# A change to a kernel

A Trainium2 kernel in Tile for eight cores. Each change is traced through the code before it is run; then its result is given, and at the end why.

## The inputs

From the reference program:

~~~python
D_MODEL = 1024
BATCH = 1
SEQ = 512
DEPTH = 1
MEM_LEN = 256
EPS = 1e-6
SSD_HEADS = 16
SSD_HEAD_DIM = 64
SSD_WIDTH = SSD_HEADS * SSD_HEAD_DIM
SSD_GROUPS = 4
SSD_STATE = 128
CONV_WIDTH = 4
SSD_CHUNK = 128
CONV_CH = SSD_WIDTH + 2 * SSD_GROUPS * SSD_STATE
DA_HEADS = 8
DA_HEAD_DIM = 64
DA_V_DIM = 2 * DA_HEAD_DIM
DA_WIDTH = DA_HEADS * DA_V_DIM
Q_BLOCK = 128
NUM_BUCKETS = 32
MAX_DISTANCE = 128
IN_SIZES = (SSD_WIDTH, CONV_CH, SSD_HEADS, DA_WIDTH, DA_WIDTH, DA_WIDTH)
IN_WIDTH = SSD_WIDTH + CONV_CH + SSD_HEADS + 3 * DA_WIDTH
MIX_WIDTH = SSD_WIDTH + DA_WIDTH
CROSS_HEADS = 4
CROSS_HEAD_DIM = D_MODEL // CROSS_HEADS
D_FF = 2816
kernel_name = 'hymba_ssd_diffattn_macaron_layer'
~~~

The reference program's inputs, by name, type and shape, before any split over the cores:

~~~text
x: bfloat16 [1, 512, 1024]
mem: bfloat16 [1, 256, 1024]
norm_ffn1_w: bfloat16 [1, 1024]
ffn1_w_in: bfloat16 [1, 1024, 5632]
ffn1_w_out: bfloat16 [1, 2816, 1024]
norm_mix_w: bfloat16 [1, 1024]
w_in_mix: bfloat16 [1, 1024, 6160]
conv_w: bfloat16 [1, 4, 2048]
conv_b: bfloat16 [1, 2048]
dt_bias: bfloat16 [1, 16]
a_log: bfloat16 [1, 16]
d_skip: bfloat16 [1, 16]
ssd_norm_w: bfloat16 [1, 1024]
lambda_q1: bfloat16 [1, 64]
lambda_k1: bfloat16 [1, 64]
lambda_q2: bfloat16 [1, 64]
lambda_k2: bfloat16 [1, 64]
subln_w: bfloat16 [1, 128]
rel_bias: bfloat16 [32, 8]
w_out_mix: bfloat16 [1, 2048, 1024]
norm_cross_w: bfloat16 [1, 1024]
norm_mem_w: bfloat16 [1, 1024]
w_cq: bfloat16 [1, 1024, 1024]
w_ck: bfloat16 [1, 1024, 1024]
w_cv: bfloat16 [1, 1024, 1024]
w_co: bfloat16 [1, 1024, 1024]
norm_ffn2_w: bfloat16 [1, 1024]
ffn2_w_in: bfloat16 [1, 1024, 5632]
ffn2_w_out: bfloat16 [1, 2816, 1024]
norm_final_w: bfloat16 [1024]
~~~

## The kernel

This version passes the check below.

~~~python
import math
import numpy as np
import concourse.bass as bass
from concourse import mybir
BF = mybir.dt.bfloat16
HF = mybir.dt.float16
F32 = mybir.dt.float32
I32 = mybir.dt.int32
AF = mybir.ActivationFunctionType
AL = mybir.AluOpType
AX = mybir.AxisListType
EPS = 1e-6
LAMBDA_INIT = 0.8 - 0.6 * math.exp(-0.0)
ALL8 = ("core_a", "core_b", "hbm")
NEG = -1.0e30
def input_shard_spec():
    return {
        "ffn1_w_out": (None, ALL8, None),
        "ffn2_w_out": (None, ALL8, None),
        "w_cq": (None, None, ("core_a", "core_b")),
        "w_ck": (None, None, ("core_a", "core_b")),
        "w_cv": (None, None, ALL8),
        "w_co": (None, ALL8, None),
        "rel_bias": (None, ALL8),
        "dt_bias": (None, ALL8),
        "a_log": (None, ALL8),
        "d_skip": (None, ALL8),
        "ssd_norm_w": (None, ALL8),
    }
def _const_table():
    t = np.zeros((128, 4 * 128 + 512 + 8 * 8), dtype=np.float32)
    r = np.arange(128)
    t[:, 0:128] = np.eye(128)
    t[:, 128:256] = np.eye(128)[::-1]
    t[:, 256:384] = (r[:, None] <= r[None, :])
    t[:, 384:512] = np.where(r[:, None] > r[None, :], NEG, 0.0)
    n = 511 - np.arange(512)
    nf = np.maximum(n, 1).astype(np.float32)
    large = 16 + (np.log(nf / np.float32(16)) / np.float32(math.log(8.0)) * np.float32(16)).astype(np.int32)
    bucket = np.where(n < 16, n, np.minimum(large, 31))
    t[bucket, 512 + np.arange(512)] = 1.0
    return t
def _pair_table():
    c = np.arange(8)
    return (c[:, None] // 2 == c[None, :] // 2).astype(np.float32)
def kernel(tc, ins, outs):
    import ml_dtypes
    nc = tc.nc
    out = outs[0]
    V, S, G, T = nc.vector, nc.scalar, nc.gpsimd, nc.tensor
    GROUPS = [list(range(8))]
    ctab = nc.inline_tensor(_const_table().astype(ml_dtypes.bfloat16), name="ctab")
    ptab = nc.inline_tensor(_pair_table(), name="ptab")
    brow_d = nc.dram_tensor("bias_row", [640], BF)
    with (
        tc.sbuf_pool(name="cst", bufs=1) as cp,
        tc.sbuf_pool(name="tmp", bufs=2) as tp,
        tc.psum_pool(name="ps", bufs=8) as pp,
    ):
        def ps():
            return pp.tile([128, 512], F32, name="ps", tag="ps")
        def psb():
            return pp.tile([128, 1024], HF, name="psb", tag="ps")
        def keep(shape, dt, name):
            return cp.tile(shape, dt, name=name)
        def tmp(shape, dt, name, bufs=None):
            return tp.tile(shape, dt, name=name, tag=name, **({} if bufs is None else {"bufs": bufs}))
        D = nc.sync.dma_start
        x_in = ins["x"][0]
        xh = [cp.tile([128, 2, 1024], BF, name=f"x{h}", tag="rows", bufs=2) for h in range(2)]
        ct = keep([128, 1088], BF, "ct")
        nc.scalar.dma_start(out=ct[:, 0:1024], in_=ctab[:, 0:1024])
        D(out=xh[0][:], in_=x_in[0:256, :].rearrange("(c p) d -> p c d", p=128))
        pid = nc.sync.partition_id()
        def nvec(name):
            t = keep([128, 8], BF, "v_" + name)
            nc.scalar.dma_start(out=t[:], in_=(ins[name][0] if len(ins[name].shape) == 2 else ins[name][:]).rearrange("(p k) -> p k", p=128))
            return t
        nw = {n: nvec(n) for n in ("norm_ffn1_w", "norm_mix_w", "norm_cross_w", "norm_mem_w", "norm_ffn2_w", "norm_final_w")}
        def kp(ap):
            return ap.rearrange("(p k) c -> p k c", p=128)
        def load_win(name):
            g = cp.tile([128, 8, 352], BF, name=name + "_g", tag="win_g")
            u = cp.tile([128, 8, 352], BF, name=name + "_u", tag="win_u")
            src = kp(ins[name][0])
            for k0 in (0, 4):
                D(out=g[:, k0:k0 + 4, :], in_=src[:, k0:k0 + 4, bass.ds(pid * 352, 352)])
                D(out=u[:, k0:k0 + 4, :], in_=src[:, k0:k0 + 4, bass.ds(pid * 352 + 2816, 352)])
            return g, u
        def load_wout(name):
            w = cp.tile([128, 3, 1024], BF, name=name, tag="wout")
            src = ins[name][0]
            D(out=w[:, 0:2, :], in_=src[0:256, :].rearrange("(j p) c -> p j c", p=128))
            D(out=w[0:96, 2, :], in_=src[256:352, :])
            return w
        w1 = load_win("ffn1_w_in")
        D(out=xh[1][:], in_=x_in[256:512, :].rearrange("(c p) d -> p c d", p=128))
        w1o = load_wout("ffn1_w_out")
        xr = keep([32, 2, 1024], BF, "xr")
        for h in range(2):
            for j in range(2):
                D(out=xr[16 * j:16 * j + 16, h, :], in_=x_in[bass.ds(pid * 16 + (256 * h + 128 * j), 16), :])
        wm = kp(ins["w_in_mix"][0])
        pair = pid // 2
        wT = keep([128, 8, 5, 128], BF, "wT")
        for i, off in ((1, 1024 + 1024 + pair * 128), (2, 1024 + 1536 + pair * 128), (0, 1024 + pid * 128)):
            D(out=wT[:, :, i, :], in_=wm[:, :, bass.ds(off, 128)])
        wZ = keep([128, 8, 258], BF, "wZ")
        D(out=wZ[:, :, 256:258], in_=wm[:, :, bass.ds(3072 + pid * 2, 2)])
        D(out=wZ[:, :, 0:128], in_=wm[:, :, bass.ds(pid * 128, 128)])
        D(out=wZ[:, :, 128:256], in_=wm[:, :, bass.ds(3088 + 2048 + pid * 128, 128)])
        for i, off in ((3, 3088 + pid * 128), (4, 3088 + 1024 + pid * 128)):
            D(out=wT[:, :, i, :], in_=wm[:, :, bass.ds(off, 128)])
        wmo = keep([128, 2, 1024], BF, "wmo")
        for i in range(2):
            D(out=wmo[:, i, :], in_=ins["w_out_mix"][0][bass.ds(pid * 128 + 1024 * i, 128), :])
        mem = cp.tile([128, 2, 1024], BF, name="mem", tag="rows", bufs=2)
        D(out=mem[:], in_=ins["mem"][0].rearrange("(c p) d -> p c d", p=128))
        wcq = keep([128, 8, 256], BF, "wcq")
        wck = keep([128, 8, 256], BF, "wck")
        wcv = keep([128, 8, 128], BF, "wcv")
        wco = keep([128, 1024], BF, "wco")
        D(out=wck[:], in_=kp(ins["w_ck"][0]))
        D(out=wcv[:], in_=kp(ins["w_cv"][0]))
        D(out=wcq[:], in_=kp(ins["w_cq"][0]))
        D(out=wco[:], in_=ins["w_co"][0])
        w2 = load_win("ffn2_w_in")
        w2o = load_wout("ffn2_w_out")
        pa = nc.scalar.partition_id()
        pra = pa // 2
        DS = nc.scalar.dma_start
        crow = keep([12, 128], BF, "crow")
        brow = keep([1, 3, 128], BF, "brow")
        for i, off in enumerate((pa * 128, 1024 + pra * 128, 1536 + pra * 128)):
            DS(out=crow[4 * i:4 * i + 4, :], in_=ins["conv_w"][0][:, bass.ds(off, 128)])
            DS(out=brow[:, i, :], in_=ins["conv_b"][0:1, bass.ds(off, 128)])
        dtb = keep([128, 2], BF, "dtb")
        alog = keep([128, 2], BF, "alog")
        dsk = keep([128, 2], BF, "dsk")
        for t, n in ((dtb, "dt_bias"), (alog, "a_log"), (dsk, "d_skip")):
            DS(out=t[:], in_=ins[n][0:1, :].broadcast_to([128, 2]))
        snw = keep([128, 1], BF, "snw")
        DS(out=snw[:], in_=ins["ssd_norm_w"][0].rearrange("(p o) -> p o", o=1))
        slw = keep([128, 1], BF, "slw")
        DS(out=slw[:], in_=ins["subln_w"][0].rearrange("(p o) -> p o", o=1))
        rb = keep([32, 1], BF, "rb")
        DS(out=rb[:], in_=ins["rel_bias"][:, :])
        lq = keep([128, 4, 64], BF, "lq")
        for i, n in enumerate(("lambda_q1", "lambda_k1", "lambda_q2", "lambda_k2")):
            DS(out=lq[:, i, :], in_=ins[n][0:1, :].broadcast_to([128, 64]))
        pm = keep([128, 8], F32, "pm")
        DS(out=pm[:], in_=ptab[bass.ds(pa, 1), :].broadcast_to([128, 8]))
        ident = ct[:, 0:128]
        antid = ct[:, 128:256]
        mneg = ct[:, 384:512]
        onehot = ct[0:32, 512:1024]
        rx = [[keep([128, 8, 256], HF, f"rx{i}{h}") for h in range(2)] for i in range(2)] * 2
        ev = [[keep([128, 8, 256], HF, f"ev{i}{h}") for h in range(2)] for i in range(2)]
        ev.append(ev[0])
        rss = [keep([128, 8, 2], F32, f"rss{h}") for h in range(2)]
        fin = [[keep([128, 1024], BF, f"fin{h}{j}") for j in range(2)] for h in range(2)]
        shared = [t[:] for r in rx[:2] + ev[:2] + fin for t in r] + [t[:] for t in rss]
        with tc.collective(replica_groups=GROUPS, shared_outs=shared, sems=20) as cc:
            sem = iter(cc.sems)
            def a2a(dst, src):
                s = next(sem)
                d = dst[:] if src.dtype == HF else dst[:].bitcast(BF)
                inc = cc.remote_dma_broadcast_einops(d, src, remote_sem=s, rearrange="R p S f -> S p R f")
                cc.wait_inc(s, inc, acquire=[d])
            def allg(dst, src, pattern="R p f -> S p R f"):
                s = next(sem)
                inc = cc.remote_dma_broadcast_einops(dst[:], src, remote_sem=s, repeat=pattern)
                cc.wait_inc(s, inc, acquire=[dst[:]])
            onesm = keep([128, 128], BF, "onesm")
            V.memset(onesm[:], 1.0 / 1024.0)
            ones_f = keep([128, 128], F32, "ones_f")
            V.memset(ones_f[:], 1.0)
            ones_r = keep([1, 256], BF, "ones_r")
            V.memset(ones_r[:], 1.0)
            idh = keep([128, 128], HF, "idh")
            V.tensor_copy(idh[:], ident)
            triu = keep([128, 128], F32, "triu")
            V.tensor_copy(triu[:], ct[:, 256:384])
            def rsqrt(v, n, tag, p=128):
                it = tmp([128, n], I32, "rsi" + tag)
                y = tmp([128, n], F32, "rsy" + tag)
                a = tmp([128, n], F32, "rsa" + tag)
                V.tensor_scalar(it[:p], v.bitcast(I32), 1, None, op0=AL.logical_shift_right)
                V.tensor_scalar(y[:p].bitcast(I32), it[:p], -1.0, float(0x5F3759DF), op0=AL.mult, op1=AL.add)
                for _ in range(2):
                    V.tensor_tensor(out=a[:p], in0=y[:p], in1=y[:p], op=AL.mult)
                    V.scalar_tensor_tensor(out=a[:p], in0=a[:p], scalar=-0.5, in1=v, op0=AL.mult, op1=AL.mult)
                    V.scalar_tensor_tensor(out=y[:p], in0=a[:p], scalar=1.5, in1=y[:p], op0=AL.add, op1=AL.mult)
                return y[:p]
            def evac(i, dst, src):
                if i % 2 == 0:
                    S.copy(dst, src)
                else:
                    V.tensor_copy(dst, src)
            def norm_rows(xt, wv, dst, tag):
                ss = tmp([128, 2], F32, "ss" + tag)
                for c in range(2):
                    junk = tmp([128, 1024], BF, "sqj", bufs=1)
                    S.activation(junk[:], xt[:, c, :], AF.Square, accum_out=ss[:, c:c + 1])
                v = tmp([128, 2], F32, "vv" + tag)
                V.tensor_scalar(v[:], ss[:], 1.0 / 1024.0, EPS, op0=AL.mult, op1=AL.add)
                r = rsqrt(v[:], 2, "2")
                xs = tmp([128, 2, 1024], HF, "xs", bufs=1)
                for c in range(2):
                    V.tensor_scalar(xs[:, c, :], xt[:, c, :], r[:, c:c + 1], None, op0=AL.mult)
                xv = xs[:].rearrange("p c (q m) -> p c m q", m=8)
                for m0 in (0, 4):
                    pt = psb()
                    pv = pt[:].rearrange("p (m t) -> p m t", m=4)
                    for m in range(4):
                        for c in range(2):
                            T.transpose(pv[:, m, c * 128:(c + 1) * 128], xv[:, c, m0 + m, :], idh[:])
                    V.tensor_tensor(out=dst[:, m0:m0 + 4, :], in0=pv,
                                    in1=wv[:, m0:m0 + 4].unsqueeze(2).broadcast_to([128, 4, 256]), op=AL.mult)
            def sec(ap):
                return ap.rearrange("p (q m) -> p m q", m=8)
            def out_proj(lhs_list, part):
                pv = part[:].rearrange("q s (m j p) -> q m j s p", m=8, j=2)
                for m in range(8):
                    po = ps()
                    for i, (w, r) in enumerate(lhs_list):
                        T.matmul(po[:, 0:256], sec(w)[:, m, :], r, start=i == 0, stop=i == len(lhs_list) - 1)
                    evac(m, pv[:, m], po[:, 0:256].rearrange("q (j s p) -> q j s p", j=2, s=8))
            def part_tile(dt=HF):
                return tmp([128, 8, 256], dt, "part", bufs=3)
            HID = ((0, 128), (128, 128), (256, 96))
            def ffn(win, wo, rhs, kouter, dt):
                g, u = win
                pgs = {}
                def mm(which, w, j, k):
                    o, n = HID[j]
                    if (which, j) not in pgs:
                        pgs[which, j] = ps()
                    T.matmul(pgs[which, j][:n, 0:256], w[:, k, o:o + n], rhs(k), start=k == 0, stop=k == 7)
                if kouter:
                    for k0 in (0, 4):
                        for which, w in (("g", g), ("u", u)):
                            for j in range(3):
                                for k in range(k0, k0 + 4):
                                    mm(which, w, j, k)
                hs = []
                for j, (o, n) in enumerate(HID):
                    if not kouter:
                        for k in range(8):
                            mm("g", g, j, k)
                        for k in range(8):
                            mm("u", u, j, k)
                    pg, pu = pgs["g", j], pgs["u", j]
                    th = tmp([128, 256], F32, "th")
                    S.activation(th[:n], pg[:n, 0:256], AF.Tanh, scale=0.5)
                    t = tmp([128, 256], F32, "gt")
                    V.scalar_tensor_tensor(out=t[:n], in0=th[:n], scalar=1.0, in1=pg[:n, 0:256], op0=AL.add, op1=AL.mult)
                    h = tmp([128, 256], dt, f"h{j}")
                    V.tensor_tensor(out=h[:n], in0=t[:n], in1=pu[:n, 0:256], op=AL.mult)
                    hs.append((wo[:n, j, :], h[:n]))
                part = part_tile(dt)
                out_proj(hs, part)
                return part
            xown = {}
            def bound(i, h, scale, wv, dst):
                p = ps()
                rv = rx[i][h][:] if i < 3 else rx[i][h][:].bitcast(BF)
                for r in range(8):
                    T.matmul(p[:, 0:256], ident, rv[:, r, :], start=r == 0, stop=r == 7)
                xn = tmp([128, 256], F32, f"xo{h}")
                V.scalar_tensor_tensor(out=xn[:], in0=p[:, 0:256], scalar=scale, in1=xown[h], op0=AL.mult, op1=AL.add)
                xown[h] = xn[:]
                sq = tmp([128, 256], BF, "sq")
                S.activation(sq[:], xn[:], AF.Square)
                u = tmp([128, 256], F32, "xu")
                G.tensor_tensor(out=u[:].rearrange("p (m t) -> p m t", m=8), in0=xn[:].rearrange("p (m t) -> p m t", m=8),
                                in1=wv[:].unsqueeze(2).broadcast_to([128, 8, 32]), op=AL.mult)
                pn = ps()
                for m in range(8):
                    T.matmul(pn[:, 0:32], onesm[:], sq[:, m * 32:(m + 1) * 32], start=m == 0, stop=m == 7)
                v = tmp([128, 32], F32, "bv")
                V.tensor_scalar(v[:], pn[:, 0:32], EPS, None, op0=AL.add)
                r = rsqrt(v[:], 32, "b")
                xb = tmp([128, 256], HF, "xb")
                V.tensor_tensor(out=xb[:].rearrange("p (m t) -> p m t", m=8), in0=u[:].rearrange("p (m t) -> p m t", m=8),
                                in1=r.unsqueeze(1).broadcast_to([128, 8, 32]), op=AL.mult)
                if dst is not None:
                    allg(dst, xb[:])
                else:
                    pt = psb()
                    for m in range(8):
                        T.transpose(pt[0:32, m * 128:(m + 1) * 128], xb[:, m * 32:(m + 1) * 32], idh[:])
                    fo = tmp([32, 1024], BF, "fo")
                    fv = fo[:].rearrange("t (q m) -> t m q", m=8)
                    pv = pt[0:32, :].rearrange("t (m q) -> t m q", m=8)
                    S.copy(fv[:, 0:4, :], pv[:, 0:4, :])
                    V.tensor_copy(fv[:, 4:8, :], pv[:, 4:8, :])
                    for j in range(2):
                        allg(fin[h][j], fo[16 * j:16 * j + 16, :], "R p f -> S (R p) f")
                        t0 = 256 * h + 128 * j
                        nc.sync.dma_start(out=out[0, t0:t0 + 128, :], in_=fin[h][j][:])
            def chunk_rhs(t):
                v = t[:].rearrange("q r (m j p) -> q m j r p", m=8, j=2)
                return lambda k: v[:, k]
            pcw = pp.tile([128, 1024], BF, name="pcw", tag="ps")
            T.transpose(pcw[:, 0:12], crow[:], ident[0:12, 0:12])
            cw = keep([128, 12], F32, "cw")
            V.tensor_scalar(cw[:], pcw[:, 0:12], 0.5, None, op0=AL.mult)
            diag = keep([128, 12, 128], BF, "diag")
            for i in range(12):
                G.tensor_scalar(diag[:, i, :], ident, cw[:, i:i + 1], None, op0=AL.mult)
            hb = keep([1, 3, 128], BF, "hb")
            G.tensor_scalar(hb[:], brow[:], 0.5, None, op0=AL.mult)
            V.tensor_scalar(wZ[:, :, 0:128], wZ[:, :, 0:128], 0.5, None, op0=AL.mult)
            abc = keep([128, 2], F32, "abc")
            S.activation(abc[:], alog[:], AF.Exp)
            V.tensor_scalar(abc[:], abc[:], -1.0, None, op0=AL.mult)
            slf = keep([128, 1], F32, "slf")
            V.tensor_scalar(slf[:], slw[:], 1.0 - LAMBDA_INIT, None, op0=AL.mult)
            snf = keep([128, 1], F32, "snf")
            V.tensor_copy(snf[:], snw[:])
            dskf = keep([128, 2], F32, "dskf")
            V.tensor_copy(dskf[:], dsk[:])
            lsum = keep([128, 2], F32, "lsum")
            for i in range(2):
                lj = tmp([128, 64], F32, "lj")
                V.scalar_tensor_tensor(out=lj[:], in0=lq[:, 2 * i, :], scalar=1.0, in1=lq[:, 2 * i + 1, :],
                                       op0=AL.mult, op1=AL.mult, accum_out=lsum[:, i:i + 1])
            lexp = keep([128, 2], F32, "lexp")
            S.activation(lexp[:], lsum[:], AF.Exp)
            nlam = keep([128, 1], F32, "nlam")
            V.tensor_tensor(out=nlam[:], in0=lexp[:, 1:2], in1=lexp[:, 0:1], op=AL.subtract)
            V.tensor_scalar(nlam[:], nlam[:], -LAMBDA_INIT, None, op0=AL.add)
            pb = ps()
            T.matmul(pb[0:1, :], rb[:], onehot, start=True, stop=True)
            gr = keep([1, 640], BF, "gr")
            V.memset(gr[:, 512:640], NEG)
            V.tensor_copy(gr[:, 0:512], pb[0:1, :])
            nc.scalar.dma_start(out=brow_d[:].unsqueeze(0), in_=gr[:])
            toep = keep([128, 512], BF, "toep")
            nc.scalar.dma_start(out=toep[:], in_=bass.AP(brow_d, 0, [[1, 128], [1, 512]]))
            for h in range(2):
                pt = pp.tile([128, 1024], BF, name="pxr", tag="ps")
                xv = xr[:, h, :].rearrange("t (q m) -> t m q", m=8)
                for m in range(8):
                    T.transpose(pt[:, m * 32:(m + 1) * 32], xv[:, m, :], ident[0:32, 0:32])
                xo = tmp([128, 256], F32, f"xo{h}")
                V.tensor_copy(xo[:], pt[:, 0:256])
                xown[h] = xo[:]
            ub = keep([128, 3, 516], HF, "ub")
            V.memset(ub[:, :, 0:3], 0.0)
            kT = keep([128, 512], HF, "kT")
            vtok = keep([128, 4, 128], HF, "vtok")
            states = {}
            def mixer(h):
                e = ev[0][h]
                rhs = chunk_rhs(e)
                ssm = {}
                cv = {}
                for i in (1, 2, 0):
                    p = ps()
                    for k in range(8):
                        T.matmul(p[:, 0:256], wT[:, k, i, :], rhs(k), start=k == 0, stop=k == 7)
                    evac(i, ub[:, i, 3 + 256 * h:259 + 256 * h], p[:, 0:256])
                xn2 = tmp([128, 8, 256], HF, "xn2", bufs=1)
                for j in range(2):
                    V.tensor_copy(xn2[:, :, 128 * j:128 * j + 128].rearrange("q m (r p) -> q m r p", r=8),
                                  e[:].rearrange("q r (m j p) -> q j m r p", m=8, j=2)[:, j])
                for i in (1, 2, 0):
                    p = ps()
                    T.matmul(p[:, 0:256], hb[:, i, :], ones_r[:], start=True, stop=False)
                    for w in range(4):
                        T.matmul(p[:, 0:256], diag[:, 4 * i + w, :], ub[:, i, 256 * h + w:256 * h + w + 256],
                                 start=False, stop=w == 3)
                    th = tmp([128, 256], F32, "th")
                    S.activation(th[:], p[:, 0:256], AF.Tanh)
                    c_ = tmp([128, 256], HF, f"cv{i}")
                    V.scalar_tensor_tensor(out=c_[:], in0=th[:], scalar=1.0, in1=p[:, 0:256], op0=AL.add, op1=AL.mult)
                    cv[i] = c_
                zs = []
                dx = tmp([128, 2, 2], F32, "dx")
                for c in range(2):
                    p = ps()
                    for k in range(8):
                        T.matmul(p[:, 0:258], xn2[:, k, c * 128:(c + 1) * 128], wZ[:, k, :], start=k == 0, stop=k == 7)
                    V.tensor_tensor(out=dx[:, c, :], in0=p[:, 256:258], in1=dtb[:], op=AL.add)
                    S.copy(vtok[:, 2 * h + c, :], p[:, 128:256])
                    th = tmp([128, 128], F32, "thz")
                    S.activation(th[:], p[:, 0:128], AF.Tanh)
                    z = tmp([128, 128], F32, f"zs{c}")
                    V.scalar_tensor_tensor(out=z[:], in0=th[:], scalar=1.0, in1=p[:, 0:128], op0=AL.add, op1=AL.mult)
                    zs.append(z)
                dn = tmp([128, 2, 2], F32, "dn")
                V.scalar_tensor_tensor(out=dn[:], in0=dx[:], scalar=-1.0, in1=dx[:], op0=AL.mult, op1=AL.min)
                S.activation(dn[:], dn[:], AF.Exp)
                S.activation(dn[:], dn[:], AF.Ln, bias=1.0)
                dt = tmp([128, 2, 2], F32, "dt")
                V.scalar_tensor_tensor(out=dt[:], in0=dx[:], scalar=0.0, in1=dn[:], op0=AL.max, op1=AL.add)
                la = tmp([128, 2, 2], F32, "la")
                V.tensor_tensor(out=la[:], in0=dt[:], in1=abc[:].unsqueeze(1).broadcast_to([128, 2, 2]), op=AL.mult)
                qT = tmp([128, 256], HF, "qT")
                for i in (3, 4):
                    p = ps()
                    for k in range(8):
                        T.matmul(p[:, 0:256], wT[:, k, i, :], rhs(k), start=k == 0, stop=k == 7)
                    if i == 3:
                        S.mul(qT[:], p[:, 0:256], 0.125)
                    else:
                        S.copy(kT[:, 256 * h:256 * h + 256], p[:, 0:256])
                pst = ps()
                laf = la[:].rearrange("p c k -> p (c k)")
                T.matmul(pst[:, 0:4], triu[:], laf, start=True, stop=True)
                T.matmul(pst[:, 4:8], ones_f[:], laf, start=True, stop=True)
                st = tmp([128, 12], F32, "st")
                V.tensor_copy(st[:, 0:8], pst[:, 0:8])
                V.tensor_tensor(out=st[:, 8:12], in0=st[:, 4:8], in1=st[:, 0:4], op=AL.subtract)
                es = tmp([128, 12], F32, "es")
                S.activation(es[:], st[:], AF.Exp)
                nl = tmp([128, 4], F32, "nl")
                V.tensor_scalar(nl[:], st[:, 0:4], -1.0, None, op0=AL.mult)
                ss = tmp([128, 2], F32, "ssy")
                yg = []
                for c in range(2):
                    gc = 2 * h + c
                    tsl = slice(c * 128, (c + 1) * 128)
                    pt = psb()
                    T.transpose(pt[:, 0:128], cv[0][:, tsl], idh[:])
                    if gc < 3:
                        T.transpose(pt[:, 128:256], cv[1][:, tsl], idh[:])
                    xb_ = tmp([128, 256], HF, "xbt")
                    nb = 256 if gc < 3 else 128
                    S.copy(xb_[:, 0:nb], pt[:, 0:nb])
                    xtok, btok = xb_[:, 0:128], xb_[:, 128:256]
                    xt3 = xtok.rearrange("p (k d) -> p k d", k=2)
                    xdt = tmp([128, 128], HF, "xdt")
                    V.tensor_tensor(out=xdt[:].rearrange("p (k d) -> p k d", k=2), in0=xt3,
                                    in1=dt[:, c, :].unsqueeze(2).broadcast_to([128, 2, 64]), op=AL.mult)
                    xd = tmp([128, 128], F32, "xd")
                    G.tensor_tensor(out=xd[:].rearrange("p (k d) -> p k d", k=2), in0=xt3,
                                    in1=dskf[:].unsqueeze(2).broadcast_to([128, 2, 64]), op=AL.mult)
                    pcum = ps()
                    for k in range(2):
                        T.matmul(pcum[:, k * 128:(k + 1) * 128], la[:, c, k:k + 1].broadcast_to([128, 128]), triu[:],
                                 start=True, stop=False)
                        T.matmul(pcum[:, k * 128:(k + 1) * 128], ident, mneg, start=False, stop=True)
                    ed = tmp([128, 2, 128], HF, "ed")
                    for k in range(2):
                        S.activation(ed[:, k, :], pcum[:, k * 128:(k + 1) * 128], AF.Exp, bias=nl[:, 2 * c + k:2 * c + k + 1])
                    pcb = ps()
                    T.matmul(pcb[:, 0:128], cv[1][:, tsl], cv[2][:, tsl], start=True, stop=True)
                    mt = tmp([128, 2, 128], HF, "mt")
                    V.tensor_tensor(out=mt[:], in0=ed[:], in1=pcb[:, 0:128].unsqueeze(1).broadcast_to([128, 2, 128]), op=AL.mult)
                    py = ps()
                    for k in range(2):
                        T.matmul(py[:, k * 64:(k + 1) * 64], mt[:, k, :], xdt[:, k * 64:(k + 1) * 64], start=True, stop=True)
                    y = tmp([128, 128], F32, "ysd")
                    V.tensor_tensor(out=y[:], in0=xd[:], in1=py[:, 0:128], op=AL.add)
                    if gc > 0:
                        po = ps()
                        T.matmul(po[:, 0:128], cv[2][:, tsl], states[gc][:], start=True, stop=True)
                        for k in range(2):
                            V.scalar_tensor_tensor(out=y[:, k * 64:(k + 1) * 64], in0=po[:, k * 64:(k + 1) * 64],
                                                   scalar=es[:, 2 * c + k:2 * c + k + 1], in1=y[:, k * 64:(k + 1) * 64],
                                                   op0=AL.mult, op1=AL.add)
                    if gc < 3:
                        xde = tmp([128, 128], HF, "xde")
                        V.tensor_tensor(out=xde[:].rearrange("p (k d) -> p k d", k=2),
                                        in0=xdt[:].rearrange("p (k d) -> p k d", k=2),
                                        in1=es[:, 8 + 2 * c:10 + 2 * c].unsqueeze(2).broadcast_to([128, 2, 64]), op=AL.mult)
                        pS = ps()
                        T.matmul(pS[:, 0:128], btok, xde[:], start=True, stop=True)
                        sn = keep([128, 128], HF, f"state{gc}")
                        if gc == 0:
                            S.copy(sn[:], pS[:, 0:128])
                        else:
                            for k in range(2):
                                V.scalar_tensor_tensor(out=sn[:, k * 64:(k + 1) * 64], in0=states[gc][:, k * 64:(k + 1) * 64],
                                                       scalar=es[:, 4 + 2 * c + k:5 + 2 * c + k], in1=pS[:, k * 64:(k + 1) * 64],
                                                       op0=AL.mult, op1=AL.add)
                        states[gc + 1] = sn
                    y2 = tmp([128, 128], HF, f"yg{c}")
                    V.tensor_tensor(out=y2[:], in0=y[:], in1=zs[c][:], op=AL.mult)
                    jk = tmp([128, 128], BF, "jk")
                    S.activation(jk[:], y2[:], AF.Square, accum_out=ss[:, c:c + 1])
                    yg.append(y2)
                allg(rss[h], ss[:])
                yT = tmp([128, 2, 256], HF, "yT")
                pto = psb()
                for c in range(2):
                    gq = 2 * h + c
                    nk = (gq + 1) * 128
                    nm = tmp([128, 2], F32, "nm")
                    lsm = tmp([128, 2], F32, "lsm")
                    ee = []
                    pl = [ps(), ps()]
                    for k in range(2):
                        T.matmul(pl[k][:, 0:nk], qT[64 * k:64 * k + 64, c * 128:(c + 1) * 128], kT[64 * k:64 * k + 64, 0:nk],
                                 start=True, stop=False)
                        T.matmul(pl[k][:, 0:nk], antid, toep[:, 384 - 128 * gq:512], start=False, stop=True)
                    for k in range(2):
                        V.reduce_max(nm[:, k:k + 1], pl[k][:, 0:nk], axis=AX.X, negate=True)
                        e_ = tmp([128, 512], HF, f"ea{k}")
                        S.activation(e_[:, 0:nk], pl[k][:, 0:nk], AF.Exp, bias=nm[:, k:k + 1], accum_out=lsm[:, k:k + 1])
                        ee.append(e_)
                    rl = tmp([128, 2], F32, "rl")
                    V.reciprocal(rl[:], lsm[:])
                    V.tensor_tensor(out=rl[:, 1:2], in0=rl[:, 1:2], in1=nlam[:], op=AL.mult)
                    V.tensor_scalar(ee[1][:, 0:nk], ee[1][:, 0:nk], rl[:, 1:2], None, op0=AL.mult)
                    wt = tmp([128, 512], HF, "wt")
                    V.scalar_tensor_tensor(out=wt[:, 0:nk], in0=ee[0][:, 0:nk], scalar=rl[:, 0:1], in1=ee[1][:, 0:nk],
                                           op0=AL.mult, op1=AL.add)
                    pt = psb()
                    for b in range(gq + 1):
                        T.transpose(pt[:, b * 128:(b + 1) * 128], wt[:, b * 128:(b + 1) * 128], idh[:])
                    wTt = tmp([128, 512], HF, "wTt")
                    S.copy(wTt[:, 0:nk], pt[:, 0:nk])
                    po = ps()
                    for b in range(gq + 1):
                        T.matmul(po[:, 0:128], wTt[:, b * 128:(b + 1) * 128], vtok[:, b, :], start=b == 0, stop=b == gq)
                    jk = tmp([128, 128], BF, "jk")
                    so = tmp([128, 1], F32, "so")
                    S.activation(jk[:], po[:, 0:128], AF.Square, accum_out=so[:])
                    v = tmp([128, 1], F32, "vo")
                    V.tensor_scalar(v[:], so[:], 1.0 / 128.0, EPS, op0=AL.mult, op1=AL.add)
                    r = rsqrt(v[:], 1, "o")
                    on = tmp([128, 128], HF, "on")
                    V.tensor_scalar(on[:], po[:, 0:128], r, None, op0=AL.mult)
                    T.transpose(pto[:, c * 128:(c + 1) * 128], on[:], idh[:])
                S.mul(yT[:, 1, :], pto[:, 0:256], slf[:])
                sm = tmp([128, 2, 8], F32, "sm")
                V.tensor_tensor(out=sm[:], in0=rss[h][:].rearrange("p r c -> p c r"),
                                in1=pm[:].unsqueeze(1).broadcast_to([128, 2, 8]), op=AL.mult)
                sg = tmp([128, 2], F32, "sg")
                V.reduce_sum(sg[:], sm[:], axis=AX.X)
                V.tensor_scalar(sg[:], sg[:], 1.0 / 256.0, EPS, op0=AL.mult, op1=AL.add)
                r = rsqrt(sg[:], 2, "2")
                pty = psb()
                for c in range(2):
                    yn = tmp([128, 128], HF, "yn")
                    V.tensor_scalar(yn[:], yg[c][:], r[:, c:c + 1], None, op0=AL.mult)
                    T.transpose(pty[:, c * 128:(c + 1) * 128], yn[:], idh[:])
                S.mul(yT[:, 0, :], pty[:, 0:256], snf[:])
                part = part_tile()
                out_proj([(wmo[:, 0, :], yT[:, 0, :]), (wmo[:, 1, :], yT[:, 1, :])], part)
                return part
            ckT = keep([128, 2, 256], HF, "ckT")
            cvt = keep([128, 2, 128], HF, "cvt")
            def memory():
                mT = keep([128, 8, 256], HF, "mT")
                norm_rows(mem, nw["norm_mem_w"], mT, "m")
                for j in range(2):
                    p = ps()
                    for k in range(8):
                        T.matmul(p[:, 0:256], wck[:, k, j * 128:(j + 1) * 128], mT[:, k, :], start=k == 0, stop=k == 7)
                    S.copy(ckT[:, j, :], p[:, 0:256])
                for j in range(2):
                    p = ps()
                    for k in range(8):
                        T.matmul(p[:, 0:128], mT[:, k, j * 128:(j + 1) * 128], wcv[:, k, :], start=k == 0, stop=k == 7)
                    S.copy(cvt[:, j, :], p[:, 0:128])
            def cross(h):
                rhs = chunk_rhs(ev[1][h])
                cq = tmp([128, 2, 256], HF, "cq")
                for j in range(2):
                    p = ps()
                    for k in range(8):
                        T.matmul(p[:, 0:256], wcq[:, k, j * 128:(j + 1) * 128], rhs(k), start=k == 0, stop=k == 7)
                    S.mul(cq[:, j, :], p[:, 0:256], 1.0 / 16.0)
                wTc = tmp([128, 2, 256], HF, "wTc")
                pt = psb()
                for c in range(2):
                    p = ps()
                    for j in range(2):
                        T.matmul(p[:, 0:256], cq[:, j, c * 128:(c + 1) * 128], ckT[:, j, :], start=j == 0, stop=j == 1)
                    nm = tmp([128, 1], F32, "cnm")
                    V.reduce_max(nm[:], p[:, 0:256], axis=AX.X, negate=True)
                    e_ = tmp([128, 256], HF, "ce")
                    ls = tmp([128, 1], F32, "cls")
                    S.activation(e_[:], p[:, 0:256], AF.Exp, bias=nm[:], accum_out=ls[:])
                    V.reciprocal(ls[:], ls[:])
                    V.tensor_scalar(e_[:], e_[:], ls[:], None, op0=AL.mult)
                    for b in range(2):
                        T.transpose(pt[:, b * 256 + c * 128:b * 256 + (c + 1) * 128], e_[:, b * 128:(b + 1) * 128], idh[:])
                V.tensor_copy(wTc[:], pt[:, 0:512].rearrange("p (b t) -> p b t", b=2))
                p = ps()
                for b in range(2):
                    T.matmul(p[:, 0:256], cvt[:, b, :], wTc[:, b, :], start=b == 0, stop=b == 1)
                oT = tmp([128, 256], HF, "coT")
                S.copy(oT[:], p[:, 0:256])
                part = part_tile()
                out_proj([(wco[:], oT[:])], part)
                return part
            xnT = [keep([128, 8, 256], HF, f"xnT{h}") for h in range(2)]
            H = (0, 1)
            for h in H:
                norm_rows(xh[h], nw["norm_ffn1_w"], xnT[h], "x")
                part = ffn(w1, w1o, lambda k, h=h: xnT[h][:, k, :], kouter=h == 0, dt=HF)
                a2a(rx[0][h], part[:])
            memory()
            for h in H:
                bound(0, h, 0.25, nw["norm_mix_w"], ev[0][h])
                part = mixer(h)
                a2a(rx[1][h], part[:])
            for h in H:
                bound(1, h, 1.0, nw["norm_cross_w"], ev[1][h])
                part = cross(h)
                a2a(rx[2][h], part[:])
            for h in H:
                bound(2, h, 1.0, nw["norm_ffn2_w"], ev[2][h])
                part = ffn(w2, w2o, chunk_rhs(ev[2][h]), kouter=False, dt=BF)
                a2a(rx[3][h], part[:])
            for h in H:
                bound(3, h, 0.25, nw["norm_final_w"], None)
~~~

## The check

Each version is built for the chip and then run in the instruction-level simulator with its race detector on. The run must end, and the outputs must be finite and agree with the reference within bounds. A version can fail by a data race, a semaphore race, a deadlock, NaN or inf, wrong values, a read of memory that it has not written, or a refusal by the build. The simulator fills memory that was never written with NaN and refuses most reads of bytes that still belong to an earlier tile. Tile gives a tile its slot at its first write; tiles of one tag take their slots in the order in which the code first writes them, while other ready work may be reordered; a deadlock over slots is found when the kernel is built.

## Change 1, to the kernel above

~~~diff
--- before.py
+++ after.py
@@ -13,6 +13,9 @@
 LAMBDA_INIT = 0.8 - 0.6 * math.exp(-0.0)
 ALL8 = ("core_a", "core_b", "hbm")
 NEG = -1.0e30
+ONE = {"cv0", "cv1", "cv2", "zs0", "zs1", "qT", "yT", "xu", "wTc", "cq", "xb", "sq", "h0", "h1", "h2", "coT", "yg0",
+       "yg1", "wTt", "xo0", "xo1", "fo", "lj"}
+BOTH = {"xs", "sqj"}
 def input_shard_spec():
     return {
         "ffn1_w_out": (None, ALL8, None),
@@ -55,15 +58,20 @@
     with (
         tc.sbuf_pool(name="cst", bufs=1) as cp,
         tc.sbuf_pool(name="tmp", bufs=2) as tp,
-        tc.psum_pool(name="ps", bufs=8) as pp,
+        tc.psum_pool(name="ps", bufs=4) as pp,
     ):
+        lane = [0]
         def ps():
-            return pp.tile([128, 512], F32, name="ps", tag="ps")
-        def psb():
-            return pp.tile([128, 1024], HF, name="psb", tag="ps")
+            return pp.tile([128, 512], F32, name="ps", tag=f"ps{lane[0]}")
+        def psb(dt=HF):
+            return pp.tile([128, 1024], dt, name="psb", tag=f"ps{lane[0]}")
         def keep(shape, dt, name):
             return cp.tile(shape, dt, name=name)
         def tmp(shape, dt, name, bufs=None):
+            if bufs is None:
+                bufs = 1 if name in ONE else 2
+            if name not in BOTH:
+                name = f"{name}_{lane[0]}"
             return tp.tile(shape, dt, name=name, tag=name, **({} if bufs is None else {"bufs": bufs}))
         D = nc.sync.dma_start
         x_in = ins["x"][0]
@@ -96,7 +104,7 @@
         w1 = load_win("ffn1_w_in")
         D(out=xh[1][:], in_=x_in[256:512, :].rearrange("(c p) d -> p c d", p=128))
         w1o = load_wout("ffn1_w_out")
-        xr = keep([32, 2, 1024], BF, "xr")
+        xr = tp.tile([32, 2, 1024], BF, name="xr", tag="part_1", bufs=1)
         for h in range(2):
             for j in range(2):
                 D(out=xr[16 * j:16 * j + 16, h, :], in_=x_in[bass.ds(pid * 16 + (256 * h + 128 * j), 16), :])
@@ -158,8 +166,9 @@
         ev = [[keep([128, 8, 256], HF, f"ev{i}{h}") for h in range(2)] for i in range(2)]
         ev.append(ev[0])
         rss = [keep([128, 8, 2], F32, f"rss{h}") for h in range(2)]
-        fin = [[keep([128, 1024], BF, f"fin{h}{j}") for j in range(2)] for h in range(2)]
-        shared = [t[:] for r in rx[:2] + ev[:2] + fin for t in r] + [t[:] for t in rss]
+        fin = [[ev[0][h][:].bitcast(BF).rearrange("q r t -> q (r t)")[:, 1024 * j:1024 * j + 1024] for j in range(2)]
+               for h in range(2)]
+        shared = [t[:] for r in rx[:2] + ev[:2] for t in r] + [t[:] for t in rss]
         with tc.collective(replica_groups=GROUPS, shared_outs=shared, sems=20) as cc:
             sem = iter(cc.sems)
             def a2a(dst, src):
@@ -169,8 +178,8 @@
                 cc.wait_inc(s, inc, acquire=[d])
             def allg(dst, src, pattern="R p f -> S p R f"):
                 s = next(sem)
-                inc = cc.remote_dma_broadcast_einops(dst[:], src, remote_sem=s, repeat=pattern)
-                cc.wait_inc(s, inc, acquire=[dst[:]])
+                inc = cc.remote_dma_broadcast_einops(dst, src, remote_sem=s, repeat=pattern)
+                cc.wait_inc(s, inc, acquire=[dst])
             onesm = keep([128, 128], BF, "onesm")
             V.memset(onesm[:], 1.0 / 1024.0)
             ones_f = keep([128, 128], F32, "ones_f")
@@ -227,7 +236,7 @@
                         T.matmul(po[:, 0:256], sec(w)[:, m, :], r, start=i == 0, stop=i == len(lhs_list) - 1)
                     evac(m, pv[:, m], po[:, 0:256].rearrange("q (j s p) -> q j s p", j=2, s=8))
             def part_tile(dt=HF):
-                return tmp([128, 8, 256], dt, "part", bufs=3)
+                return tmp([128, 8, 256], dt, "part", bufs=1)
             HID = ((0, 128), (128, 128), (256, 96))
             def ffn(win, wo, rhs, kouter, dt):
                 g, u = win
@@ -285,7 +294,7 @@
                 V.tensor_tensor(out=xb[:].rearrange("p (m t) -> p m t", m=8), in0=u[:].rearrange("p (m t) -> p m t", m=8),
                                 in1=r.unsqueeze(1).broadcast_to([128, 8, 32]), op=AL.mult)
                 if dst is not None:
-                    allg(dst, xb[:])
+                    allg(dst[:], xb[:])
                 else:
                     pt = psb()
                     for m in range(8):
@@ -298,11 +307,11 @@
                     for j in range(2):
                         allg(fin[h][j], fo[16 * j:16 * j + 16, :], "R p f -> S (R p) f")
                         t0 = 256 * h + 128 * j
-                        nc.sync.dma_start(out=out[0, t0:t0 + 128, :], in_=fin[h][j][:])
+                        nc.sync.dma_start(out=out[0, t0:t0 + 128, :], in_=fin[h][j])
             def chunk_rhs(t):
                 v = t[:].rearrange("q r (m j p) -> q m j r p", m=8, j=2)
                 return lambda k: v[:, k]
-            pcw = pp.tile([128, 1024], BF, name="pcw", tag="ps")
+            pcw = psb(BF)
             T.transpose(pcw[:, 0:12], crow[:], ident[0:12, 0:12])
             cw = keep([128, 12], F32, "cw")
             V.tensor_scalar(cw[:], pcw[:, 0:12], 0.5, None, op0=AL.mult)
@@ -340,7 +349,8 @@
             toep = keep([128, 512], BF, "toep")
             nc.scalar.dma_start(out=toep[:], in_=bass.AP(brow_d, 0, [[1, 128], [1, 512]]))
             for h in range(2):
-                pt = pp.tile([128, 1024], BF, name="pxr", tag="ps")
+                lane[0] = h
+                pt = psb(BF)
                 xv = xr[:, h, :].rearrange("t (q m) -> t m q", m=8)
                 for m in range(8):
                     T.transpose(pt[:, m * 32:(m + 1) * 32], xv[:, m, :], ident[0:32, 0:32])
@@ -362,7 +372,7 @@
                     for k in range(8):
                         T.matmul(p[:, 0:256], wT[:, k, i, :], rhs(k), start=k == 0, stop=k == 7)
                     evac(i, ub[:, i, 3 + 256 * h:259 + 256 * h], p[:, 0:256])
-                xn2 = tmp([128, 8, 256], HF, "xn2", bufs=1)
+                xn2 = cp.tile([128, 8, 256], HF, name=f"xn2{h}", tag=f"xnT{h}")
                 for j in range(2):
                     V.tensor_copy(xn2[:, :, 128 * j:128 * j + 128].rearrange("q m (r p) -> q m r p", r=8),
                                   e[:].rearrange("q r (m j p) -> q j m r p", m=8, j=2)[:, j])
@@ -483,7 +493,7 @@
                     jk = tmp([128, 128], BF, "jk")
                     S.activation(jk[:], y2[:], AF.Square, accum_out=ss[:, c:c + 1])
                     yg.append(y2)
-                allg(rss[h], ss[:])
+                allg(rss[h][:], ss[:])
                 yT = tmp([128, 2, 256], HF, "yT")
                 pto = psb()
                 for c in range(2):
@@ -546,7 +556,7 @@
             ckT = keep([128, 2, 256], HF, "ckT")
             cvt = keep([128, 2, 128], HF, "cvt")
             def memory():
-                mT = keep([128, 8, 256], HF, "mT")
+                mT = cp.tile([128, 8, 256], HF, name="mT", tag="xnT1")
                 norm_rows(mem, nw["norm_mem_w"], mT, "m")
                 for j in range(2):
                     p = ps()
@@ -590,24 +600,30 @@
                 part = part_tile()
                 out_proj([(wco[:], oT[:])], part)
                 return part
-            xnT = [keep([128, 8, 256], HF, f"xnT{h}") for h in range(2)]
+            xnT = [cp.tile([128, 8, 256], HF, name=f"xnT{h}", tag=f"xnT{h}") for h in range(2)]
             H = (0, 1)
             for h in H:
+                lane[0] = h
                 norm_rows(xh[h], nw["norm_ffn1_w"], xnT[h], "x")
                 part = ffn(w1, w1o, lambda k, h=h: xnT[h][:, k, :], kouter=h == 0, dt=HF)
                 a2a(rx[0][h], part[:])
+            lane[0] = 1
             memory()
             for h in H:
+                lane[0] = h
                 bound(0, h, 0.25, nw["norm_mix_w"], ev[0][h])
                 part = mixer(h)
                 a2a(rx[1][h], part[:])
             for h in H:
+                lane[0] = h
                 bound(1, h, 1.0, nw["norm_cross_w"], ev[1][h])
                 part = cross(h)
                 a2a(rx[2][h], part[:])
             for h in H:
+                lane[0] = h
                 bound(2, h, 1.0, nw["norm_ffn2_w"], ev[2][h])
                 part = ffn(w2, w2o, chunk_rhs(ev[2][h]), kouter=False, dt=BF)
                 a2a(rx[3][h], part[:])
             for h in H:
+                lane[0] = h
                 bound(3, h, 0.25, nw["norm_final_w"], None)
~~~

### Trace

1. The diff, in order.
   - `ONE` and `BOTH` are new name sets.
   - The PSUM pool goes from 8 slots of one tag to 4, with tags `ps0` and `ps1` selected by `lane[0]`. Total banks stay at 8.
   - `tmp` picks `bufs` 1 for names in `ONE` and otherwise 2, and appends the lane to the tag unless the name is in `BOTH`.
   - `xr` moves into tag `part_1` of `tmp`.
   - `fin` becomes a bf16 view of `ev[0][h]` and leaves `shared`.
   - `allg` takes an AP.
   - `part` drops to one slot per lane.
   - `pcw` and the `pxr` tiles come from `psb(BF)`.
   - `xn2` shares tag `xnT{h}`, and `mT` shares `xnT1`.
   - `lane[0]` is set before each half.

2. PSUM in the first FFN: does `kouter` with h=0 need more than 4 slots?
   - In order, k0=0 opens g0, g1, g2, u0 (4 banks of `ps0`). Then u1 must wait.
   - g0's matmuls k=4..7 come later in the code but write an already slotted tile, so they are ready work that may pass u1.
   - They let `S.activation(th[:n], pg[:n, 0:256], AF.Tanh, scale=0.5)` and the `gt` instruction finish. Those are the last readers of g0, so u1 gets its bank.
   - g1 likewise frees a bank for u2. `gt` and `th` have two slots, and u0's k=4..7 need no new tile, so h0 can finish.
   - No cycle here.

3. PSUM in the mixer.
   - `pto` is taken before the attention loop but first written by `T.transpose(pto[:, c * 128:(c + 1) * 128], on[:], idh[:])`, after c=0's `pl`, `pt` and `po`.
   - At c=1 the live set is `pto` and two `pl`. `pt` is the fourth, and the `pl` banks end at the Exp instructions, so `po` has room.
   - `cross` holds `pt` plus one `p`. `bound` holds one or two tiles. Four banks suffice in each.

4. SBUF space, because halves now have separate tags.
   - `cst`: rows 8192, ct 2176, win 11264, wout 6144, wT 10240, wZ 4128, wmo 4096, the cross weights 12288, rx and ev 32768, xnT 8192. The remaining constants, rounded to 32 bytes, add 18016. Total 117504 bytes.
   - `tmp`, per lane: about 39936 bytes of large tiles (part 4096, ea 4096, th 2048, gt 2048, wt 2048, fo 2048 and so on) and 1792 of small ones, so 41728.
   - Two lanes give 83456. Adding xs and sqj (6144), lj (256) and the memory statistics (128) gives 89984.
   - The sum is 207488. The Trainium skill's SBUF page leaves about 208 KiB after the descriptor scratch. It fits with about 5,300 to spare.

5. `ONE` tags, one at a time. A one-slot tag is safe if no access to the old tile needs the new tile.
   - `cv0..2`, `qT`, `yT`, `zs0`, `zs1`, `yg0`, `yg1`: one tile per mixer call per lane, and the next user of the tag is another call at most. `wTt` has two per call, and the c=0 tile ends at the `po` matmuls.
   - `h0..h2`: written in FFN 1 and FFN 2, far apart. `sq`, `xu`, `xb`: one per `bound`, read out within it. `lj`: the first tile is only a discarded elementwise result.
   - `xo0`, `xo1` remain, and these carry a value from one call to the next.

6. Does the residual update fit one slot?
   - In setup with lane h, `xo = tmp([128, 256], F32, f"xo{h}")` is written by `V.tensor_copy(xo[:], pt[:, 0:256])`, and `xown[h] = xo[:]`. For h=0 the tag is `xo0_0`. `"xo0"` is in `ONE`, so `bufs` is 1 and the slot is now full.
   - In `bound(0, 0, ...)`, `lane[0]` is 0 and `xn = tmp([128, 256], F32, f"xo{h}")` gives the same tag `xo0_0`, as a new tile.
   - Its first write is `V.scalar_tensor_tensor(out=xn[:], in0=p[:, 0:256], scalar=scale, in1=xown[h], op0=AL.mult, op1=AL.add)`. The same instruction reads the old tile through `in1`.
   - The new tile needs the slot at this instruction. The old tile gives up the slot only after all its accessors, and this instruction is one of them. It therefore waits on its own completion.
   - Could reordering help? No: no other instruction ends the old tile's life. Could the write go in place? `xn` is a distinct tile from a fresh `tmp` call, so nothing printed makes it the old one.
   - In the earlier version the pool default of two slots let old and new stand together, alternating over the four `bound` calls. The same self-wait holds for `xo1_1`.

7. `xr` in `part_1`: written by four DMAs and last read by the `pxr` transposes. The first `part_1` tile belongs to FFN 1 with h=1, coded later, so it waits for those transposes. They need only `ps0` and `ps1` banks, which come free. No cycle.

8. `xn2` and `mT` tags.
   - The writes on `xnT1` run xnT1, mT, xn2 of h=1. On `xnT0` they run xnT0, xn2 of h=0.
   - Each earlier tile ends at matmuls before the next one's code, and the memory matmuls do not read a later tile.

9. `fin` over `ev[0][h]`: may a peer still be reading `ev[2][h]` when another core broadcasts `fo`?
   - A core reaches `bound(3, h)`'s result only after `rx[3][h]` holds parts from all cores.
   - Each part comes from hidden tiles whose matmuls read that core's `ev[2][h]`, so every peer's reads precede the broadcast.
   - j=0 and j=1 fill disjoint halves of 1024 bf16 each, 2048 in all, equal to 8*256. The `fin` tiles leave `shared`, but `ev[:2]` stays in it.

10. Semaphores: a2a 8, `ev` broadcasts 6, `rss` 2, `fin` 4, which is 20 and equals `sems=20`. Each transfer keeps its own semaphore.

11. Weighing. PSUM, space and the shared-tag moves close. The single-slot `xo0` and `xo1` tags do not: one instruction both reads the tile in the only slot and first-writes the tile that needs it. That holds on every schedule and should be met while slots are assigned, before any simulation. The forecast is a slot deadlock at build, at the `scalar_tensor_tensor` in `bound`.

Verdict before the run: it deadlocks (chance of passing: 3 in 100).

### Result

The version deadlocked.

~~~text
concourse.bass_interp.DeadlockException: Deadlock detected!
Tile xo0_0_701 (needed by I-702, InstTensorScalarPtr from kernel.py::280) is waiting for a slot of tag 'xo0_0' (without tag= or offset=, a tile's tag is its name) of pool 'tmp' (bufs=1); all of that tag's slots are held by xo0_0_277.
Tile xo1_1_1109 (needed by I-1110, InstTensorScalarPtr from kernel.py::280) is waiting for a slot of tag 'xo1_1' (without tag= or offset=, a tile's tag is its name) of pool 'tmp' (bufs=1); all of that tag's slots are held by xo1_1_288.
If the tiles on a line above must be live at the same time, raise bufs= for their tag or give some of them another tag.
Core 0, ins I-704, InstActivation from kernel.py::283 deadlocked waiting for instruction I-702, InstTensorScalarPtr from kernel.py::280 to complete in instruction I-704
Core 0, ins I-706, InstTensorTensor from kernel.py::285 deadlocked waiting for instruction I-702, InstTensorScalarPtr from kernel.py::280 to complete in instruction I-706
Core 0, ins I-708, InstMatmult from kernel.py::289 deadlocked waiting for instruction I-704, InstActivation from kernel.py::283 to complete in instruction I-708
Core 0, ins I-709, InstMatmult from kernel.py::289 deadlocked waiting for instruction I-704, InstActivation from kernel.py::283 to complete in instruction I-709
Core 0, ins I-709, InstMatmult from kernel.py::289 deadlocked waiting for instruction I-708, InstMatmult from kernel.py::289 to start in instruction I-709
Core 0, ins I-710, InstMatmult from kernel.py::289 deadlocked waiting for instruction I-709, InstMatmult from kernel.py::289 to start in instruction I-710
Core 0, ins I-712, InstMatmult from kernel.py::289 deadlocked waiting for instruction I-704, InstActi
~~~

## Trying a fix

Step 6 found this. The message's `xo0_0_701`, needed by I-702, is the new `xn`; `xo0_0_277` is the setup tile read through `in1`. I-1110 repeats it for `xo1_1`. Both names must leave `ONE`, because old and new must coexist.

~~~diff
--- before.py
+++ after.py
@@ -15,5 +15,5 @@
 NEG = -1.0e30
 ONE = {"cv0", "cv1", "cv2", "zs0", "zs1", "qT", "yT", "xu", "wTc", "cq", "xb", "sq", "h0", "h1", "h2", "coT", "yg0",
-       "yg1", "wTt", "xo0", "xo1", "fo", "lj"}
+       "yg1", "wTt", "fo", "lj"}
 BOTH = {"xs", "sqj"}
 def input_shard_spec():
~~~

Each residual tag gets two slots, so `xn` is written beside the tile it reads, and the old one ends there. `xo0` exists only in lane 0 and `xo1` only in lane 1, so the cost is 2048 bytes: 209536 of about 208 KiB, leaving about 3,300. No other one-slot tag feeds its own successor. What remains is a fault hidden behind this deadlock, perhaps in the `fin` view or the four-bank lanes; steps 2, 3 and 9 argue against one. Chance of passing: 87 in 100.

The patched version passed the check.

The run confirms that two slots each for `xo0` and `xo1` end the deadlock and that no second fault was behind it for this check; the patched version was not run on a chip. It cures the fault. It gives up only the one-slot saving on two tags, 2048 bytes. "Both names must leave `ONE`" is too strong: each `bound` could instead write its result into the old tile. No other place needs mending.

## Why change 1 failed

A slot is freed only after every accessor of its old tile. That is the pool model, and the message bears it out. An instruction that reads the old tile and first-writes a new one of the same one-slot tag therefore waits on itself.

The kernel before the change had the same read and write, protected by the pool's `bufs=2`. The build stops while the instructions are being ordered, so no program exists and nothing reaches a chip.

The trace in hindsight. Step 6 decided it and holds. Step 5 is false in "`xo0`, `xo1` remain": `wTc`, `cq`, `coT` and `fo` were not examined either; each gets one tile per lane, so they close. The other counts hold: 20 semaphores, and 207488 bytes with about 5,300 spare. The patched version has 209536, with about 3,300 spare. It keeps four PSUM slots per lane, the shared `xnT` and `part_1` tags and `fin` over `ev[0]`, so the doubts of steps 2, 3 and 7 to 9 are settled for the check. No step rested on left-out lines.

To carry over. When a pool tag is cut to one slot, check every access to the old tile: if one of them is the instruction that first writes the new tile, as here, or needs that first write to be done, the new tile never gets the slot.
